# Two-layer modulated trunk: recurrent and state-space mixers with gated FFNs

A Trainium2 kernel in Tile, and a series of changes to it. Each change is traced through the code, then its result is given.

Weights and modulation rows stand in one list, `seq`; the SP queue loads each into a `raw` tile of three slots, and `split_next` either turns a weight into high and low float32r halves or reduces a row to one column of `mod`. `lin_tile` uses three matmuls per 128-wide slice of the contraction, on activations held as a high and a low tile, such as `hhi` and `hlo`, and accumulates in one of eight PSUM banks. The mixers' remaining work is in Python generators, called chains, which `run` steps between matmuls when a model clock says that their inputs are ready and which `force` steps until a condition holds. `Ordered` keeps each engine's instructions in the order of the code, and Tile adds the waits for data and for slots.

## The inputs

The reference program's inputs, by name, type and shape:

~~~text
x: float32 [1, 256, 2048]
c: float32 [1, 2048]
ada_mix_w: float32 [2, 2048, 6144]
ada_mix_b: float32 [2, 6144]
ada_ffn_w: float32 [2, 2048, 6144]
ada_ffn_b: float32 [2, 6144]
hg_w_in: float32 [1, 2048, 7440]
hg_w_out: float32 [1, 2048, 2048]
rwkv_mu: float32 [1, 3328]
rwkv_w0: float32 [1, 1024]
rwkv_w2: float32 [1, 64, 1024]
rwkv_a0: float32 [1, 1024]
rwkv_a2: float32 [1, 64, 1024]
rwkv_g2: float32 [1, 128, 1024]
rwkv_k_k: float32 [1, 1024]
rwkv_k_a: float32 [1, 1024]
rwkv_r_k: float32 [1, 16, 64]
rwkv_ln_w: float32 [1, 1024]
rwkv_ln_b: float32 [1, 1024]
gdn_conv_w: float32 [1, 4, 3072]
gdn_a_log: float32 [1, 8]
gdn_dt_bias: float32 [1, 8]
gdn_norm_w: float32 [1, 128]
ssm_w_in: float32 [1, 2048, 10304]
ssm_conv_w: float32 [1, 4, 6144]
ssm_conv_b: float32 [1, 6144]
ssm_dt_bias: float32 [1, 64]
ssm_a_log: float32 [1, 64]
ssm_d: float32 [1, 64]
ssm_norm_w: float32 [1, 4096]
ssm_w_out: float32 [1, 4096, 2048]
ffn_w1: float32 [2, 2048, 5632]
ffn_w3: float32 [2, 2048, 5632]
ffn_w2: float32 [2, 5632, 2048]
final_norm_w: float32 [2048]
~~~

## The kernel

This version passes the check below. Parts that the changes do not touch are left out, as marked.

~~~python
import math
from contextlib import ExitStack
import numpy as np
import concourse.bass as bass
import concourse.tile as tile
from concourse import mybir
from concourse._compat import with_exitstack
F32 = mybir.dt.float32
F32R = mybir.dt.float32r
AF = mybir.ActivationFunctionType
ALU = mybir.AluOpType
AX = mybir.AxisListType
PSUM = bass.MemoryType.PSUM
DRAM = bass.MemoryType.DRAM
P = 128
T = 256
KT = 16
NH = 44
NHH = 22
EPS = 1e-5
KAPPA = -0.5 * math.exp(-0.5)
_COLS = [
# ... lines 23 to 26 left out
COL = {}
# ... lines 28 to 31 left out
NPRM = _n
_ROWS = [("gal", 8), ("gdt", 8), ("sal", 64), ("sdt", 64)]
ROW = {}
_n = 0
for _k, _w in _ROWS:
    ROW[_k] = _n
    _n += _w
NROW = _n
_CST = [("ident", 128), ("tri", 128), ("gmask", 384), ("lvl", 64 * 3), ("id16", 256),
        ("blk2", 64), ("ones", 128), ("smask", 258)]
CST = {}
_n = 0
for _k, _w in _CST:
    CST[_k] = _n
    _n += _w
NCST = _n
LEVELS = (16, 32, 64)
RAW = 3
HALF = 3
FLIGHT = 3
AHEAD = 0.0
BACKLOG = 2500.0
def _constants():
    c = np.zeros((P, NCST), np.float32)
    i = np.arange(P)
    c[:, CST["ident"]:CST["ident"] + P] = np.eye(P)
    tri = (i[:, None] <= i[None, :]).astype(np.float32)
    c[:, CST["tri"]:CST["tri"] + P] = tri
    strict = (i[:, None] < i[None, :]).astype(np.float32)
    c[:, CST["gmask"]:CST["gmask"] + 384] = np.concatenate([tri, strict, tri], 1)
    for n, b in enumerate(LEVELS):
        cols = [j for j in range(P) if (j // b) % 2 == 0]
        m = np.zeros((P, 64), np.float32)
        for q, j in enumerate(cols):
            m[:, q] = (i // b == j // b + 1)
        c[:, CST["lvl"] + 64 * n:CST["lvl"] + 64 * (n + 1)] = m
    c[:, CST["id16"]:CST["id16"] + 256] = np.eye(16, dtype=np.float32).reshape(1, 256)
    c[:64, CST["blk2"]] = 1.0
    c[64:, CST["blk2"] + 1] = 1.0
    c[:, CST["ones"]:CST["ones"] + P] = 1.0
    sm = np.ones((P, 258), np.float32)
    sm[:, 0] = 0.0
    sm[:, 129] = 0.0
    c[:, CST["smask"]:CST["smask"] + 258] = sm
    return c
def _tiles(w, cols=None):
    k, n = w.shape
    return np.ascontiguousarray(
        w.reshape(k // P, P, n // P, P).transpose(2, 1, 0, 3))
def _percol(v):
    v = np.asarray(v)
    return np.ascontiguousarray(v.reshape(-1, P).T)
def prepare(i):
# ... lines 85 to 112 left out
    for j in range(8):
        for q in range(3):
            order.append(w[:, 1024 * q + P * j:1024 * q + P * (j + 1)])
    for j in range(8):
        for q in range(3):
            o = 3328 + 1024 * q + P * j
            order.append(w[:, o:o + P])
    order.append(w[:, 3328 + 3072:3328 + 4096])
    d["hgin"] = _tiles(np.concatenate(order, 1))
    d["hgout"] = _tiles(i["hg_w_out"][0])
# ... lines 123 to 128 left out
    for g in range(8):
        order += [bb[:, g], cc[:, g], xx[:, g]]
        if g >= 1:
            order.append(zz[:, g - 1])
    order.append(zz[:, 7])
    d["ssin"] = _tiles(np.concatenate(order, 1))
    so = _tiles(i["ssm_w_out"][0])
    d["ssout"] = np.ascontiguousarray(
        so.reshape(16, P, 2, 16, P).transpose(2, 0, 1, 3, 4))
    w13 = [np.stack([_tiles(i["ffn_w1"][l]), _tiles(i["ffn_w3"][l])], 1) for l in range(2)]
    d["w13"] = np.stack(w13)
    w2 = [_tiles(i["ffn_w2"][l]).reshape(16, P, 2, 2, 11, P).transpose(2, 0, 3, 1, 4, 5)
          for l in range(2)]
    d["w2"] = np.ascontiguousarray(np.stack(w2))
    return d
class Clock:
    SEM = 140.0
    def __init__(self):
        self.free, self.wr, self.rd, self.alias, self.mark, self.dma = {}, {}, {}, {}, 0.0, 0.0
        self.last = {}
    def at(self, eng):
        return self.free.get(eng, 0.0)
    @staticmethod
    def n(x):
        r = 1
        for _, k in list(x.ap)[1:]:
            r *= k
        return r
    def keys(self, x):
        b = getattr(x, "bass_ap", None)
        if b is None:
            return []
        q = b.tensor
        name = self.alias.get(q.name, q.name)
        ap = list(b.ap)
        if not name.startswith(("h", "y", "x", "t", "g", "R", "M")) or len(ap) < 2:
            return [name]
        f = 1
        for k in list(q.shape)[1:]:
            f *= k
        o = b.offset % f
        e = o + sum((k - 1) * st for st, k in ap[1:])
        return [(name, z) for z in range(o // 256, e // 256 + 1)]
    def cost(self, i, name):
        e = i.engine
        o = i.outs[0]
        n = max(self.n(x) for x in list(i.outs) + list(i.ins) if getattr(x, "ap", None))
        t = mybir.EngineType
        if e == t.PE:
            nn, m = self.n(o), self.n(i.ins[1])
            if name == "transpose":
                return 109.0
            if i.ins[0].dtype == F32R:
                return max(107.0, 0.425 * nn)
            return max(430.0 if nn < 60 and m > 64 else 214.0 if m > 64 else 121.0, 1.68 * nn)
        if e == t.DVE:
            ps = any(getattr(getattr(x, "bass_ap", None), "tensor", None) is not None
                     and x.bass_ap.tensor.name.startswith("bank") for x in list(i.outs) + list(i.ins))
            if name in ("tensor_scalar", "tensor_copy") and not ps:
                return 65.0 + 0.53 * n
            return (130.0 if name == "scalar_tensor_tensor" else 70.0) + 1.05 * n
        if e == t.Activation:
            return 95.0 + 0.83 * n
        if e == t.Pool:
            return 500.0 if n <= 16 else 120.0 + (4.0 if name == "tensor_scalar" else 2.4) * n
        return 60.0
    def issue(self, i, name):
        e = i.engine
        t = self.at(e)
        dma = "DMA" in type(i).__name__
        for x in i.ins:
            for k in self.keys(x):
                w = self.wr.get(k)
                if w is not None:
                    t = max(t, w[0] + (0.0 if w[1] == e else self.SEM))
        for x in i.outs:
            for k in self.keys(x):
                for d in (self.wr, self.rd):
                    w = d.get(k)
                    if w is not None:
                        t = max(t, w[0] + (0.0 if w[1] == e else self.SEM))
        if dma:
            self.free[e] = t + 470.0
            by = 4 * max(self.n(x) * list(x.ap)[0][1] for x in (i.outs[0], i.ins[0]))
            self.dma = max(self.dma, t + 1300.0) + by / 360.0
            end = self.dma + 950.0
            e = "dma"
        else:
            end = t + self.cost(i, name)
            self.free[e] = end
        for x in i.ins:
            for k in self.keys(x):
                self.rd[k] = max(self.rd.get(k, (0.0, e)), (end, e), key=lambda q: q[0])
        for x in i.outs:
            for k in self.keys(x):
                self.wr[k] = (end, e)
        self.mark = max(self.mark, end)
class Ordered:
    def __init__(self, tc, eng, clock):
        self._tc, self._eng, self._clock = tc, eng, clock
        self._last = clock.last
    def __getattr__(self, name):
        f = getattr(self._eng, name)
        def call(*a, **k):
            n = len(self._tc.nc.cur_bb.bb.instructions)
            r = f(*a, **k)
            for i in self._tc.nc.cur_bb.bb.instructions[n:]:
                p = self._last.get(i.engine)
                if p is not None:
                    self._tc.add_manual_dep(
                        i, p, mybir.DependencyInfo(mybir.DependencyClass.NoSync,
                                                   mybir.DependencyReason.DATA),
                        reason="program order")
                self._last[i.engine] = i.name
# ... lines 243 to 246 left out
    def __init__(self, gen, main, after):
        self.gen, self.main, self.after = gen, main, after
        self.ready, self.done, self.wait = 0.0, False, None
@with_exitstack
def trunk(ctx: ExitStack, tc: tile.TileContext, I, out):
    nc = tc.nc
    clock = Clock()
    V, S, G, PE, SP = (Ordered(tc, e, clock) for e in (nc.vector, nc.scalar, nc.gpsimd, nc.tensor, nc.sync))
    pool = lambda name, bufs=1, **k: ctx.enter_context(tc.tile_pool(name=name, bufs=bufs, **k))
    cp = pool("cp")
    wp = pool("wp")
    mp = pool("mp")
# ... lines 259 to 262 left out
    ET = mybir.EngineType
    def nm(s):
        uid[0] += 1
        return f"{s}_{uid[0]}"
    def mm(out_, lhsT, rhs, start, stop):
        PE.matmul(out_, lhsT, rhs, start=start, stop=stop)
    def tp(out_, in_):
        k = in_.shape[0]
        PE.transpose(out_, in_, ident[0:k, 0:k])
    banks = [pp_.tile([P, 512], F32, name=f"bank{q}") for q in range(8)]
    bname = [b.name if hasattr(b, 'name') else b.tensor.name for b in banks]
    busy = set()
    mine = [[]]
    def bank(keep=False):
        q = min((q for q in range(8) if q not in busy),
                key=lambda q: max(d.get(bname[q], (0.0,))[0] for d in (clock.wr, clock.rd)))
        busy.add(q)
        if not keep:
            mine[-1].append(q)
        return banks[q]
    def release(t):
        busy.discard(next(q for q in range(8) if banks[q] is t))
    def step(c):
        mine.append([])
        m, clock.mark = clock.mark, 0.0
        try:
            c.wait = next(c.gen)
        except StopIteration:
            c.done = True
            chains.remove(c)
        c.ready = max(clock.mark, c.ready)
        clock.mark = m
        busy.difference_update(mine.pop())
    def blocked(c):
        return any(not a.done for a in c.after) or (c.wait is not None and not c.wait())
    def run():
        again = True
        while again:
            again = False
            pe = clock.at(ET.PE)
            for c in list(chains):
                if blocked(c) or c.ready > pe + AHEAD:
                    continue
                if max(clock.at(ET.DVE), clock.at(ET.Activation)) > pe + BACKLOG:
                    return
                step(c)
                again = True
                break
    def spawn(gen, main=False, after=()):
        c = Chain(gen, main, list(after))
        c.ready = clock.at(ET.PE)
        chains.append(c)
        return c
    def force(stop):
        while not stop():
            step(min((c for c in chains if not blocked(c)), key=lambda c: c.ready))
    def start(gen, after=()):
        room(FLIGHT - 1)
        c = spawn(gen, True, after)
        run()
        return c
    def room(n):
        force(lambda: sum(c.main for c in chains) <= n)
    def drain():
        force(lambda: not chains)
    x_in = tc.tile_pool(name="xin", bufs=1, side="right", reuse_waits="tile")
    x0 = x_in.__enter__().tile([P, KT, T], F32, name="xin")
    cst = cp.tile([P, NCST], F32, name="cst")
    prm = cp.tile([P, NPRM], F32, name="prm")
    rows = cp.tile([P, NROW], F32, name="rows")
    silc = cp.tile([P, 2048], F32, name="silc")
    SP.dma_start(silc, I["crow"].to_broadcast([P, 2048]))
    S.dma_start(x0, I["xT"])
    S.dma_start(cst, I["cst"])
    S.dma_start(prm, I["prm"])
    S.dma_start(rows, I["rows"].to_broadcast([P, NROW]))
    S.activation(silc, silc, AF.Silu)
    hhi = cp.tile([P, KT, T], F32R, name="hhi")
    hlo = cp.tile([P, KT, T], F32R, name="hlo")
    h2 = (hhi, hlo)
    def K(name, n=None):
        w = dict(_CST)[name] if n is None else n
        return cst[:, CST[name]:CST[name] + w]
    ident, tri = K("ident"), K("tri")
    ones1 = K("ones", 64)
    def prc(name, j=0, n=1):
        return prm[:, COL[name] + j:COL[name] + j + n]
    def rowc(name):
        o = ROW[name]
        return rows[:, o:o + dict(_ROWS)[name]]
    half_neg = cp.tile([P, 32], F32, name="half_neg")
    G.memset(half_neg, -0.5)
    half_pos = cp.tile([P, 32], F32, name="half_pos")
    G.memset(half_pos, 0.5)
    mod = cp.tile([P, 4, 48], F32, name="mod")
    seq = []
    def plan(weights, adas):
        a, n = list(adas), len(weights)
        per, c = len(a) / max(n, 1), 0.0
        for w in weights:
            seq.append(("w",) + w)
            c += per
            while a and c >= 1.0:
                seq.append(("a",) + a.pop(0))
                c -= 1.0
        seq.extend(("a",) + q for q in a)
    ada_of = lambda l, qs: [(l, q, n) for q in qs for n in range(16)]
    KA, KM = 12, 5
    w_in0 = [(I["hgin"][n], KT) for n in range(59)]
    w_out0 = [(I["hgout"][m, :, 0:KA], KA) for m in range(KM)]
    w_out0 += [(I["hgout"][m, :, KA:KT], KT - KA) for m in range(KM)]
    w_out0 += [(I["hgout"][m], KT) for m in range(KM, 16)]
    w_in1 = [(I["ssin"][n], KT) for n in range(81)]
    w_out1 = [(I["ssout"][h, m], KT) for h in range(2) for m in range(16)]
    def w_ffn(li):
        r = []
        for half in range(2):
            r += [(I["w13"][li, NHH * half + j, q], KT) for j in range(NHH) for q in range(2)]
            r += [(I["w2"][li, half, m, q], 11) for m in range(16) for q in range(2)]
        return r
    plan([], ada_of(0, (1, 0)))
    plan(w_in0 + w_out0, ada_of(0, (2,)) + ada_of(1, (1, 0)))
    plan(w_ffn(0), ada_of(1, (2,)) + ada_of(2, (1, 0, 2)))
    plan(w_in1 + w_out1, ada_of(3, (1, 0)))
    plan(w_ffn(1)[:44], ada_of(3, (2,)))
    plan(w_ffn(1)[44:], [])
    st = {"raw": 0, "item": 0, "off": 0}
    raws, halves = {}, []
    after_ada = {}
    def issue_raw():
        while st["raw"] < len(seq) and st["raw"] < st["item"] + RAW:
            it = seq[st["raw"]]
            raw = wp.tile([P, 2048], F32, tag="raw", name=nm("raw"), bufs=RAW)
            if it[0] == "w":
                SP.dma_start(raw[:, :it[2] * P], it[1])
            else:
                SP.dma_start(raw, I["ada"][it[1], 16 * it[2] + it[3]])
            raws[st["raw"]] = raw
            st["raw"] += 1
    def ada_row(raw, l, q, n):
        pt = cp.tile([P, 2], F32, tag="adap", name=nm("adap"), bufs=4)
        for e in range(2):
            es = slice(1024 * e, 1024 * (e + 1))
            V.tensor_tensor_reduce(raw[:, es], raw[:, es], silc[:, es], 1.0, 0.0, ALU.mult, ALU.add,
                                   pt[:, e:e + 1])
        m = mod[:, l, 16 * q + n:16 * q + n + 1]
        V.scalar_tensor_tensor(m, pt[:, 0:1], prc("adab", 48 * l + 16 * q + n), pt[:, 1:2],
                               ALU.add, ALU.add)
        if q == 1:
            V.tensor_scalar(m, m, 1.0, None, ALU.add)
        if (l, q, n) in after_ada:
            after_ada.pop((l, q, n))()
    def split_next():
        while st["item"] < len(seq):
            issue_raw()
            i = st["item"]
            it, raw = seq[i], raws[i]
            if it[0] == "a":
                ada_row(raw, *it[1:])
                raws.pop(i)
                st["item"] += 1
                continue
            n = min(8, it[2] - st["off"])
            a, b = st["off"] * P, (st["off"] + n) * P
            hi = wp.tile([P, 1024], F32R, tag="whi", name=nm("whi"), bufs=HALF)
            lo = wp.tile([P, 1024], F32R, tag="wlo", name=nm("wlo"), bufs=HALF)
            S.activation(hi[:, :b - a], raw[:, a:b], AF.Copy)
            V.tensor_tensor(lo[:, :b - a], raw[:, a:b], hi[:, :b - a].bitcast(F32), ALU.subtract)
            halves.append((hi, lo, n))
            st["off"] += n
            if st["off"] == it[2]:
                st["off"] = 0
                st["item"] += 1
                raws.pop(i)
            issue_raw()
            return
    def prefetch():
        while len(halves) < HALF - 1 and st["item"] < len(seq):
            split_next()
    def lin_tile(ps, act, kts, first=True, last=True):
        ahi, alo = act
        kts = list(kts)
        done = 0
        while done < len(kts):
            if not halves:
                split_next()
            hi, lo, n = halves.pop(0)
            prefetch()
            for i in range(n):
                kt = kts[done + i]
                wh = hi[:, i * P:(i + 1) * P]
                a, z = first and done + i == 0, last and done + i == len(kts) - 1
                PE.matmul(ps, wh, ahi[:, kt, :], start=a, stop=False)
                PE.matmul(ps, wh, alo[:, kt, :], start=False, stop=False)
                PE.matmul(ps, lo[:, i * P:(i + 1) * P], ahi[:, kt, :], start=False, stop=z)
                if i % 2 == 1:
                    run()
            done += n
    def split(hi, lo, src):
        S.activation(hi, src, AF.Copy)
        V.tensor_tensor(lo, src, hi.bitcast(F32), ALU.subtract)
    def rpow(o, ps, n, scale, eps, expo=half_neg):
        t = mp.tile([P, 32], F32, tag="rpow", name=nm("rpow"), bufs=4)
        V.tensor_scalar(t[:, :n], ps, scale, eps, ALU.mult, ALU.add)
        G.tensor_tensor(o, t[:, :n], expo[:, :n], ALU.pow)
    def bcast_tok(rb, rst):
        for n in range(2):
            mm(rb[:, n * P:(n + 1) * P], rst[:, n:n + 1].to_broadcast([P, P]), ident, True, True)
    sqa = {}
    def sq_add(src, kt):
        sq = mp.tile([P, T], F32, tag="sq", name=nm("sq"), bufs=2)
        S.activation(sq, src, AF.Square)
        if kt == 0:
            sqa["a"] = cp.tile([P, T], F32, tag="sqacc", name=nm("sqacc"), bufs=1)
            V.tensor_copy(sqa["a"], sq)
        else:
            V.tensor_tensor(sqa["a"], sqa["a"], sq, ALU.add)
    def rstd_x():
        ps = bank(True)
        for n in range(2):
            mm(ps[:, 64 * n:64 * n + 64], sqa["a"][:, n * P:(n + 1) * P], ones1, True, True)
        r = cp.tile([P, 2], F32, tag="rstd", name=nm("rstd"), bufs=2)
        rpow(r, ps[:, 0:128:64], 2, 1.0 / 2048, EPS)
        release(ps)
        rb = bank(True)
        bcast_tok(rb, r)
        return rb
    def scaled(l, t, x, kt):
        G.tensor_scalar(t[:, kt, :], x[:, kt, :], mod[:, l, 16 + kt:17 + kt], None, ALU.mult)
    def shifted(l, u, kt):
        sh = mod[:, l, kt:kt + 1]
        S.activation(hhi[:, kt, :], u, AF.Identity, bias=sh)
        V.scalar_tensor_tensor(hlo[:, kt, :], u, sh, hhi[:, kt, :].bitcast(F32), ALU.add, ALU.subtract)
    def norm_mod(l, t):
        rb = rstd_x()
        for kt in range(KT):
            V.tensor_tensor(t[:, kt, :], t[:, kt, :], rb[:, :T], ALU.mult)
            shifted(l, t[:, kt, :], kt)
        release(rb)
    def out_tile(l, m, ps, x, nxt=None):
        V.scalar_tensor_tensor(x[:, m, :], ps[:, 0:T], mod[:, l, 32 + m:33 + m], x[:, m, :],
                               ALU.mult, ALU.add)
        release(ps)
        if nxt is not None:
            sq_add(x[:, m, :], m)
            if nxt[0] < 4:
                scaled(nxt[0], nxt[1], x, m)
    def ffn(l, x, t):
        with tc.tile_pool(name=f"ffn{l}", bufs=1, reuse_waits="tile") as fp:
            ghi = fp.tile([P, NHH, T], F32R, name=f"ghi{l}")
            glo = fp.tile([P, NHH, T], F32R, name=f"glo{l}")
            for half in range(2):
                for jj in range(NHH):
                    ps = bank(True)
                    for q in range(2):
                        lin_tile(ps[:, q * T:(q + 1) * T], h2, range(KT))
                    s = fp.tile([P, T], F32, tag="fs", name=nm("fs"), bufs=2)
                    g = fp.tile([P, T], F32, tag="fg", name=nm("fg"), bufs=2)
# ... lines 521 to 524 left out
                for m in range(16):
                    ps = bank(True)
                    for q in range(2):
                        lin_tile(ps[:, 0:T], (ghi, glo), range(11 * q, 11 * q + 11), q == 0, q == 1)
                    out_tile(l, m, ps, x, (l + 1, t) if half == 1 else None)
    WB = [11]
    def work(mx, n=T):
        return mx.tile([P, 260], F32, tag="w", name=nm("w"), bufs=WB[0])[:, :n]
    def keeper(mx, two, three=()):
        def t(s, n=T):
            if s in two:
                return mx.tile([P, 512], F32, tag="d", name=nm("d" + s), bufs=7)[:, :n]
            if n <= 16:
                return mx.tile([P, 16], F32, tag="s" + s, name=nm("s" + s), bufs=4)[:, :n]
            return work(mx, n)
        return t
    ring, lane = [0], []
    MS = P * P + P
    scrA = [dr.tile([4 * MS], F32, name=f"scrA{q}") for q in range(FLIGHT)]
    scrU = [dr.tile([4 * MS], F32, name=f"scrU{q}") for q in range(FLIGHT)]
    def diag(q):
        return q.rearrange("(l r) -> l r", r=MS // 8)[:, 0:16 * P].rearrange(
            "l (s c) -> l s c", c=P)[:, :, 0:16]
    def flat(q):
        return q.rearrange("(m r) -> m r", m=4)[:, 0:P * P].rearrange("m (p c) -> p m c", p=P)
    m3 = lambda q: q.rearrange("p (m c) -> p m c", m=4)
    def tri_inverse(zt, ip, nAT, res):
        U = ip.tile([P, 512], F32, tag="U", name=nm("U"), bufs=FLIGHT)
        Tm = ip.tile([P, 512], F32, tag="Tm", name=nm("Tm"), bufs=2)
        res.append(U)
        r = ring[0] % FLIGHT
        ring[0] += 1
        yield
        SP.dma_start(flat(scrA[r]), m3(nAT))
        yield lambda: not lane
        lane.append(1)
        L = ip.tile([32, 256], F32, tag="La", name=nm("La"), bufs=1)
        W = ip.tile([32, 256], F32, tag="Wa", name=nm("Wa"), bufs=1)
        X = ip.tile([32, 256], F32, tag="Xa", name=nm("Xa"), bufs=1)
# ... lines 564 to 566 left out
        for s_ in range(15):
            sh = [32, s_ + 1, 15 - s_]
            G.tensor_tensor(x3[:, 0:s_ + 1, s_ + 1:], w3[:, 0:s_ + 1, s_:s_ + 1].to_broadcast(sh),
                            l3[:, s_:s_ + 1, s_ + 1:].to_broadcast(sh), ALU.mult)
            G.tensor_tensor(w3[:, 0:s_ + 1, s_ + 1:], w3[:, 0:s_ + 1, s_ + 1:],
                            x3[:, 0:s_ + 1, s_ + 1:], ALU.add)
            yield
        yield
        SP.dma_start(diag(scrU[r]), w3)
        lane.pop()
        yield
        SP.dma_start(m3(U), flat(scrU[r]))
# ... lines 579 to 581 left out
        for n, b in enumerate(LEVELS):
            ev = lambda t: t.rearrange("p (q e b) -> p q e b", e=2, b=b)[:, :, 0, :]
            od = lambda t: t.rearrange("p (q e b) -> p q e b", e=2, b=b)[:, :, 1, :]
            cm = lambda t: t.rearrange("p (q b) -> p q b", b=b)
            ps = bank()
            for m in range(4):
                mm(cm(ps[:, 64 * m:64 * m + 64]), nAT[:, P * m:P * m + P], ev(Tm[:, P * m:P * m + P]),
                   True, True)
            Z = zt[n]
            lm = cst[:, CST["lvl"] + 64 * n:CST["lvl"] + 64 * (n + 1)].rearrange("p (q b) -> p q b", b=b)
            m4 = lambda t: t.rearrange("p (m q) b -> p m q b", m=4)
            lm = lm.unsqueeze(1).to_broadcast([P, 4, 64 // b, b])
            V.tensor_tensor(m4(ev(Z)), m4(cm(ps[:, 0:256])), lm, ALU.mult)
# ... lines 595 to 609 left out
    def softplus(o, v, n, sp):
        t = lambda s: work(sp, n)
        a, e, s, q, p = t("a"), t("e"), t("s"), t("q"), t("p")
        V.scalar_tensor_tensor(a, v, -1.0, v, ALU.mult, ALU.max)
        S.activation(e, a, AF.Exp, scale=-1.0)
        V.tensor_scalar(s, e, 2.0, None, ALU.add)
# ... lines 616 to 623 left out
        V.tensor_scalar(p, p, 2.0, None, ALU.mult)
        V.scalar_tensor_tensor(o, v, 0.0, p, ALU.max, ALU.add)
    pads = {}
    def pad_tiles(mx, name, shape, n, zero):
        pads[name] = [[mx.tile(shape, F32, name=f"{name}{q}") for q in range(n)], 0]
        for q in pads[name][0]:
            G.memset(zero(q), 0.0)
    def pad(name):
        p = pads[name]
        p[1] += 1
        return p[0][p[1] % len(p[0])]
    def conv_silu(mx, ps, items):
        tl = []
        for o, src, w, bias in items:
            c, y = pad("pad"), work(mx)
            S.activation(c[:, 3:], src, AF.Copy)
            if bias is None:
                S.activation(y, src, AF.Copy, scale=w[3])
            else:
                S.activation(y, src, AF.Identity, scale=w[3], bias=bias)
            tl.append((c, y))
        release(ps)
        yield
# ... lines 647 to 651 left out
        for (o, src, w, bias), (c, y) in zip(items, tl):
            th.append(work(mx))
            S.activation(th[-1], y, AF.Tanh, scale=0.5)
        yield
        for (o, src, w, bias), (c, y), z in zip(items, tl, th):
            V.scalar_tensor_tensor(o, z, 1.0, y, ALU.add, ALU.mult)
    def taps(wname, i, n):
        return [prc(wname, q * n + i) for q in range(4)]
    def tok_proj(n, mx):
        ps = bank(True)
        lin_tile(ps[:, 0:T], h2, range(KT))
        f = work(mx)
        S.activation(f[0:n, :], ps[0:n, 0:T], AF.Copy)
        release(ps)
        return f
    def tok_major(f, n):
        o = bank()
        for c in range(2):
            tp(o[:, c * n:(c + 1) * n], f[0:n, c * P:(c + 1) * P])
        return o
    n2 = lambda q: q.rearrange("p (n t) -> p n t", n=2)
    xg = {}
    def open_x(name, src=None):
        xg[name] = tc.tile_pool(name=name, bufs=1, side="right", reuse_waits="tile")
        x = xg[name].__enter__().tile([P, KT, T], F32, name=name)
        if src is not None:
            SP.dma_start(x, src)
        return x
    def close_x(name):
        xg[name].__exit__(None, None, None)
    def layer0():
        with tc.tile_pool(name="y0", bufs=1, reuse_waits="tile") as yp:
            ymix = yp.tile([P, KT, T], F32, name="ymix0")
            with tc.tile_pool(name="mi0", bufs=1, reuse_waits="tile") as ip, \
                    tc.tile_pool(name="mx0", bufs=1, reuse_waits="tile") as mx:
                need = mixer0(ymix, mx, ip)
                force(lambda: all(c.done for c in need))
                for kt in range(KA):
                    split(hhi[:, kt, :], hlo[:, kt, :], ymix[:, kt, :])
# ... lines 691 to 698 left out
            for m in range(16):
                if m < KM:
                    ps = pss[m]
                    lin_tile(ps[:, 0:T], h2, range(KA, KT), False, True)
                else:
                    ps = bank(True)
                    lin_tile(ps[:, 0:T], h2, range(KT))
                out_tile(0, m, ps, x, (1, t))
        return x, t
    def mixer0(ymix, mx, ip):
        zt = []
        for b in LEVELS:
            z = ip.tile([P, 512], F32, name=f"z0_{b}")
            G.memset(z, 0.0)
            zt.append(z)
        for q in range(FLIGHT):
            SP.dma_start(flat(scrU[q]), m3(zt[0]))
            for z in (scrU[q], scrA[q]):
                SP.dma_start(z.rearrange("(m r) -> m r", m=4)[:, P * P:], zt[0][0:4, 0:P])
        pad_tiles(mx, "pad", [P, T + 3], 4, lambda q: q[:, 0:3])
        pad_tiles(mx, "thw", [P, 258], 2, lambda q: n2(q)[:, :, 0:1])
        pad_tiles(mx, "S0", [P, P], FLIGHT, lambda q: q)
        pre = mx.tile([P, 26 + 16 + 8], F32, name="pre0")
        omu, hw0, ha0, hka = pre[:, :26], pre[:, 26:34], pre[:, 34:42], pre[:, 42:50]
# ... lines 723 to 726 left out
        oka = mx.tile([P, 8], F32, name="oka")
        V.tensor_scalar(oka, prc("ka", 0, 8), -0.5, 1.0, ALU.mult, ALU.add)
        def lin(ps):
            lin_tile(ps, h2, range(KT))
        def shift(o, ps, muc):
            t = pad("pad")[:, 2:]
            S.activation(t[:, 1:], ps, AF.Copy, scale=prc("mu", muc))
            V.scalar_tensor_tensor(o, ps, omu[:, muc:muc + 1], t[:, 0:T], ALU.mult, ALU.add)
        g0 = {"done": set(), "gate": set()}
        gates = spawn(gdn_gates(mx, tok_proj(16, mx), g0))
        ps = bank(True)
        lin(ps[:, 0:T])
        lin(ps[:, T:2 * T])
        la = mx.tile([P, T], F32, name="la")
        lg = mx.tile([P, T], F32, name="lg")
        low = spawn(low_rank(ps, shift, la, lg))
        need = []
        for j in range(8):
            lora = mx.tile([P, 3, P], F32, tag="lora", name=nm("lora"), bufs=FLIGHT + 1)
# ... lines 746 to 750 left out
            lin(ps2[:, 0:T])
            need.append(start(rwkv_pair(j, ps, ps2, shift, la, lg, lora, (hw0, ha0, hka, oka), mx, ip, zt,
                                        ymix), [low]))
        for j in range(4):
            room(FLIGHT - 1)
            big = mx.tile([P, 2, 3, T], F32, tag="big", name=nm("gqkv"), bufs=FLIGHT)
            cv = [gates]
            for i in range(2):
# ... lines 759 to 762 left out
                lin(ps[:, T:2 * T])
                cv.append(spawn(conv_silu(mx, ps, [
                    (q[:, 0, :], ps[:, T:2 * T], taps("gcw", 8 + h, 24), None),
                    (q[:, 1, :], ps[:, 0:T], taps("gcw", h, 24), None)])))
                ps2 = bank(True)
                lin(ps2[:, 0:T])
                cv.append(spawn(conv_silu(mx, ps2, [
                    (q[:, 2, :], ps2[:, 0:T], taps("gcw", 16 + h, 24), None)])))
            c = start(gdn_pair(j, big, g0, mx, ip, zt, ymix), cv)
            if 8 + 2 * j < KA:
                need.append(c)
        for j in range(4):
            ps = bank(True)
            for i in range(2):
                lin(ps[:, i * T:(i + 1) * T])
            c = spawn(z_gate(j, ps, g0, mx, ymix))
            if 8 + 2 * j < KA:
                need.append(c)
        return need
    def low_rank(ps, shift, la, lg):
        shift(la, ps[:, 0:T], 24)
        shift(lg, ps[:, T:2 * T], 25)
        release(ps)
        yield
        S.activation(la[0:64, :], la[0:64, :], AF.Tanh)
        S.activation(lg, lg, AF.Tanh, scale=0.5)
        V.tensor_scalar(lg, lg, 0.5, 0.5, ALU.mult, ALU.add)
    def z_gate(j, ps, g0, mx, ymix):
# ... lines 791 to 794 left out
        for i in range(2):
            h = 2 * j + i
            y = ymix[:, 8 + h, :]
            z = th[i] if h in g0["done"] else y
            V.scalar_tensor_tensor(z, th[i], 1.0, ps[:, i * T:(i + 1) * T], ALU.add, ALU.mult)
            if h in g0["done"]:
                V.tensor_tensor(y, y, z, ALU.mult)
            else:
                g0["gate"].add(h)
        release(ps)
    def rwkv_pair(j, ps, ps2, shift, la, lg, lora, hp, mx, ip, zt, ymix):
        hw0, ha0, hka, oka = hp
        t = keeper(mx, ("AQ", "tok"))
        jc = slice(j, j + 1)
        r, k, v = t("r"), t("k"), t("v")
        shift(r, ps[:, 0:T], j)
# ... lines 811 to 830 left out
        E = t("E", 258)
# ... lines 832 to 839 left out
        AQ = t("AQ", 512)
# ... lines 841 to 857 left out
        for n in range(2):
            ns = slice(n * P, (n + 1) * P)
            mm(ps_s[:, 64 * n:64 * n + 64], sq[:, ns], K("blk2"), True, True)
            mm(ps_s[:, 128 + 64 * n:192 + 64 * n], rk[:, ns], K("blk2"), True, True)
# ... lines 862 to 872 left out
        nAT = ip.tile([P, 512], F32, tag="nAT", name=nm("nAT"), bufs=FLIGHT)
        GM = mx.tile([P, 2, 3, T], F32, tag="big", name=nm("GM"), bufs=FLIGHT)
        GM = GM.rearrange("p a b t -> p (a b t)").rearrange("p (m c) -> p m c", m=4)
# ... lines 876 to 888 left out
        U = res[0]
        S0 = pad("S0")
        ps_y = bank(True)
        for n in range(2):
# ... lines 893 to 900 left out
            R, SA = t("R", P), t("SA", P)
# ... lines 902 to 956 left out
    def gdn_gates(mx, fm, g0):
        t = lambda s, n=16: mx.tile([P, n], F32, name="gg" + s)
# ... lines 959 to 981 left out
        scr = dr.tile([16, P], F32, name="gscr")
# ... lines 983 to 993 left out
    def gdn_pair(j, big, g0, mx, ip, zt, ymix):
        beta, ngcc, egc, negc, wse, scr = g0["g"]
        t = keeper(mx, ("sq", "R", "QK", "kt"))
        nAT = ip.tile([P, 512], F32, tag="nAT", name=nm("nAT"), bufs=FLIGHT)
        R, QK, kt = t("R", 512), t("QK", 512), t("kt", 256)
        st_ = []
        for i in range(2):
# ... lines 1001 to 1003 left out
            E = t("E")
# ... lines 1005 to 1054 left out
        U = res[0]
# ... lines 1056 to 1131 left out
    def layer1(x):
        with tc.tile_pool(name="y1", bufs=1, reuse_waits="tile") as yp:
            ymix = yp.tile([P, 32, T], F32, name="ymix1")
            with tc.tile_pool(name="mx1", bufs=1, reuse_waits="tile") as mx:
# ... lines 1136 to 1144 left out
            with tc.tile_pool(name="yo1", bufs=1, reuse_waits="tile") as fp:
                yhi = fp.tile([P, KT, T], F32R, name="yhi1")
                ylo = fp.tile([P, KT, T], F32R, name="ylo1")
# ... lines 1148 to 1154 left out
    def mixer1(ymix, mx):
        WB[0] = 10
        pad_tiles(mx, "pad", [P, T + 3], 3, lambda q: q[:, 0:3])
        t1 = lambda s, n: mx.tile([P, n], F32, name="s1" + s)
        pre = [t1(s, n) for s, n in (("hdt", 128), ("nac", 128), ("wsd", 64))]
        scr = dr.tile([P, P], F32, name="sscr")
        prev = spawn(ssd_steps(mx, tok_proj(64, mx), pre, scr))
        t = lambda s, n=T, b=1, tag=None: mx.tile([P, n], F32, tag="m" + (tag or s), name=nm("m" + s), bufs=b)
        def gate(g):
            yg = [ymix[:, 4 * g + i, :] for i in range(4)]
            acc = t("gsa", b=2)
            cs = [ssd[g]]
            for i2 in range(2):
                ps = bank(True)
                for i in range(2):
                    lin_tile(ps[:, i * T:(i + 1) * T], h2, range(KT))
                cs.append(spawn(gate_part(ps, yg[2 * i2:2 * i2 + 2], acc, i2), after=cs))
            ends.append(spawn(gate_end(g, yg, acc), after=cs[1:]))
# ... lines 1173 to 1188 left out
        def gate_end(g, yg, acc):
            pst = bank()
            for n in range(2):
                mm(pst[:, 64 * n:64 * n + 64], acc[:, n * P:(n + 1) * P], ones1, True, True)
            r = t("gr", 2, 2)
            rpow(r, pst[:, 0:128:64], 2, 1.0 / 512, 4 * EPS)
            yield
            rb = bank()
            bcast_tok(rb, r)
            for i in range(4):
                V.scalar_tensor_tensor(yg[i], yg[i], prc("snw", 4 * g + i), rb[:, 0:T],
                                       ALU.mult, ALU.mult)
# ... lines 1201 to 1247 left out
    def softplus_row(o, u, mx):
        softplus(o, u, 128, mx)
    def ssd_group(g, bT, cT, xs, pre, t, ymix):
# ... lines 1251 to 1253 left out
        M = t("ar", 2048, 1)
# ... lines 1255 to 1333 left out
    def first(kt):
        def f():
            scaled(0, t0, x0, kt)
            V.tensor_tensor(t0[:, kt, :], t0[:, kt, :], rb0[:, :T], ALU.mult)
        return f
# ... lines 1339 to 1358 left out
    for kt in range(KT):
        o = mp.tile([P, T], F32, tag="fin", name=nm("fin"), bufs=2)
# ... lines 1361 to 1363 left out
def kernel(**inputs):
    import concourse.bacc as bacc
    from concourse.bass_utils import run_bass_kernel_spmd
    d = prepare(inputs)
    nc = bacc.Bacc("TRN2", target_bir_lowering=False, num_devices=1)
    aps = {k: nc.dram_tensor("in_" + k, v.shape, F32, kind="ExternalInput").ap() for k, v in d.items()}
    out = nc.dram_tensor("out_0", (P, KT, T), F32, kind="ExternalOutput").ap()
    with tile.TileContext(nc) as tc:
        trunk(tc, aps, out)
    r = run_bass_kernel_spmd(nc, [{"in_" + k: v for k, v in d.items()}], core_ids=[0])
    y = r.results[0]["out_0"]
    return np.ascontiguousarray(y.transpose(1, 0, 2).reshape(2048, T).T)[None]
~~~

## The check

Each version is built for the chip and then run in the instruction-level simulator with its race detector on. The run must end, and the outputs must be finite and agree with the reference within bounds. A version can fail by a data race (a PSUM bank conflict among them), a semaphore race, a deadlock, NaN or inf, wrong values, a read of memory that it has not written, or a refusal by the build. The simulator fills memory that was never written with NaN and refuses most reads of bytes that still belong to an earlier tile. Tile gives a tile its slot at its first write; tiles of one tag take their slots in the order in which the code first writes them, while other ready work may be reordered; a deadlock over slots is found when the kernel is built.

## Change 1, to the kernel above

This one passes the check and is taken as given; a later change starts from it.

~~~diff
--- before.py
+++ after.py
@@ -405,6 +405,17 @@
             es = slice(1024 * e, 1024 * (e + 1))
             V.tensor_tensor_reduce(raw[:, es], raw[:, es], silc[:, es], 1.0, 0.0, ALU.mult, ALU.add,
                                    pt[:, e:e + 1])
+        ada_sum(pt, l, q, n)
+    def ada_slow(raw, l, q, n):
+        pt = cp.tile([P, 2], F32, tag="adap", name=nm("adap"), bufs=4)
+        for e in range(2):
+            es = slice(1024 * e, 1024 * (e + 1))
+            G.tensor_tensor(raw[:, es], raw[:, es], silc[:, es], ALU.mult)
+            yield
+            S.activation(raw[:, es], raw[:, es], AF.Copy, accum_out=pt[:, e:e + 1])
+        yield
+        ada_sum(pt, l, q, n)
+    def ada_sum(pt, l, q, n):
         m = mod[:, l, 16 * q + n:16 * q + n + 1]
         V.scalar_tensor_tensor(m, pt[:, 0:1], prc("adab", 48 * l + 16 * q + n), pt[:, 1:2],
                                ALU.add, ALU.add)
~~~

## Change 2, to the kernel above

~~~diff
--- before.py
+++ after.py
@@ -49,7 +49,7 @@
 RAW = 3
 HALF = 3
 FLIGHT = 3
-AHEAD = 0.0
+AHEAD = 200.0
 BACKLOG = 2500.0
 def _constants():
     c = np.zeros((P, NCST), np.float32)
@@ -410,8 +410,6 @@
                                ALU.add, ALU.add)
         if q == 1:
             V.tensor_scalar(m, m, 1.0, None, ALU.add)
-        if (l, q, n) in after_ada:
-            after_ada.pop((l, q, n))()
     def split_next():
         while st["item"] < len(seq):
             issue_raw()
~~~

The change raises `AHEAD` from 0.0 to 200.0 and removes the two lines of `ada_row` that pop and call entries of `after_ada`. Two things are to be checked: whether chains stepped earlier by `run` still find a free bank and their inputs already written, and whether every callback registered in `after_ada` is still called, so that `t0` is written before it is read.

`AHEAD` stands in one test, `c.ready > pe + AHEAD`, so 200.0 lets `run` step a chain up to 200 modelled nanoseconds earlier. The same line still skips a chain for which `blocked(c)` holds. `bank` takes only banks outside `busy`, and `step` hands back those taken without `keep`. This place leaves no operand unwritten.

`plan([], ada_of(0, (1, 0)))` puts 32 rows at the head of `seq`. `split_next` passes them in one loop by `continue` and returns only after it has split the first half of the first weight. `first(kt)` and layer 0's `shifted` need `mod` columns that `ada_row` writes inside this loop, and `after_ada.pop((l, q, n))()` was the hand-over to them.

Without it the loop writes 32 columns and no activation: the callbacks stay in the dictionary, and `t0` and then `hhi` get no values. The `split(hhi[:, kt, :], hlo[:, kt, :], ymix[:, kt, :])` in `layer0` stands after `mixer0`. In `mixer0`, `tok_proj(16, mx)` reaches `PE.matmul(ps, wh, ahi[:, kt, :], start=a, stop=False)` and reads `hhi` never written. On a chip the product would be of whatever those bytes held.

Verdict: it reads memory that it has not written, or goes out of bounds.

Result: the version read memory that it had not written, or went out of bounds.

~~~text
RuntimeError: Attempt to read data for sbuf tensor hhi_91 (id: 11) accessed memory that's uninitialized
~~~

## Change 3, on top of change 1

~~~diff
--- before.py
+++ after.py
@@ -142,7 +142,14 @@
     d["w2"] = np.ascontiguousarray(np.stack(w2))
     return d
 class Clock:
-    SEM = 140.0
+    @staticmethod
+    def lag(a, b):
+        t = mybir.EngineType
+        if a == b:
+            return 0.0 if a == t.PE else 120.0
+        if b == t.PE:
+            return 260.0
+        return 200.0 if a == t.PE else 150.0
     def __init__(self):
         self.free, self.wr, self.rd, self.alias, self.mark, self.dma = {}, {}, {}, {}, 0.0, 0.0
         self.last = {}
@@ -200,13 +207,13 @@
             for k in self.keys(x):
                 w = self.wr.get(k)
                 if w is not None:
-                    t = max(t, w[0] + (0.0 if w[1] == e else self.SEM))
+                    t = max(t, w[0] + self.lag(w[1], e))
         for x in i.outs:
             for k in self.keys(x):
                 for d in (self.wr, self.rd):
                     w = d.get(k)
                     if w is not None:
-                        t = max(t, w[0] + (0.0 if w[1] == e else self.SEM))
+                        t = max(t, w[0] + self.lag(w[1], e))
         if dma:
             self.free[e] = t + 470.0
             by = 4 * max(self.n(x) * list(x.ap)[0][1] for x in (i.outs[0], i.ins[0]))
@@ -382,15 +389,16 @@
         return r
     plan([], ada_of(0, (1, 0)))
     plan(w_in0 + w_out0, ada_of(0, (2,)) + ada_of(1, (1, 0)))
-    plan(w_ffn(0), ada_of(1, (2,)) + ada_of(2, (1, 0, 2)))
-    plan(w_in1 + w_out1, ada_of(3, (1, 0)))
+    plan(w_ffn(0), ada_of(1, (2,)) + ada_of(2, (1, 0, 2)) + ada_of(3, (1, 0)))
+    plan(w_in1 + w_out1, [])
     plan(w_ffn(1)[:44], ada_of(3, (2,)))
     plan(w_ffn(1)[44:], [])
-    st = {"raw": 0, "item": 0, "off": 0}
-    raws, halves = {}, []
+    st = {"raw": 0, "item": 0, "off": 0, "freed": 0}
+    raws, halves, late, known = {}, [], [], set()
+    SLOW = {(0, 2), (1, 0), (1, 1)}
     after_ada = {}
     def issue_raw():
-        while st["raw"] < len(seq) and st["raw"] < st["item"] + RAW:
+        while st["raw"] < len(seq) and st["raw"] - st["freed"] < RAW:
             it = seq[st["raw"]]
             raw = wp.tile([P, 2048], F32, tag="raw", name=nm("raw"), bufs=RAW)
             if it[0] == "w":
@@ -413,6 +421,7 @@
             G.tensor_tensor(raw[:, es], raw[:, es], silc[:, es], ALU.mult)
             yield
             S.activation(raw[:, es], raw[:, es], AF.Copy, accum_out=pt[:, e:e + 1])
+        free_raw()
         yield
         ada_sum(pt, l, q, n)
     def ada_sum(pt, l, q, n):
@@ -421,18 +430,30 @@
                                ALU.add, ALU.add)
         if q == 1:
             V.tensor_scalar(m, m, 1.0, None, ALU.add)
-        if (l, q, n) in after_ada:
-            after_ada.pop((l, q, n))()
+        known.add((l, q, n))
+    def modc(l, q, n):
+        force(lambda: (l, q, n) in known)
+        return mod[:, l, 16 * q + n:16 * q + n + 1]
     def split_next():
         while st["item"] < len(seq):
             issue_raw()
             i = st["item"]
+            force(lambda: st["raw"] > i)
             it, raw = seq[i], raws[i]
             if it[0] == "a":
-                ada_row(raw, *it[1:])
                 raws.pop(i)
                 st["item"] += 1
+                if it[1:3] in SLOW:
+                    spawn(ada_slow(raw, *it[1:]))
+                else:
+                    ada_row(raw, *it[1:])
+                    free_raw()
+                    late.append(it[1:])
+                    if len(late) > 1 and late[-2] in after_ada:
+                        after_ada.pop(late[-2])()
                 continue
+            if late and late[-1] in after_ada:
+                after_ada.pop(late[-1])()
             n = min(8, it[2] - st["off"])
             a, b = st["off"] * P, (st["off"] + n) * P
             hi = wp.tile([P, 1024], F32R, tag="whi", name=nm("whi"), bufs=HALF)
@@ -445,8 +466,11 @@
                 st["off"] = 0
                 st["item"] += 1
                 raws.pop(i)
-            issue_raw()
+                free_raw()
             return
+    def free_raw():
+        st["freed"] += 1
+        issue_raw()
     def prefetch():
         while len(halves) < HALF - 1 and st["item"] < len(seq):
             split_next()
@@ -499,9 +523,9 @@
         bcast_tok(rb, r)
         return rb
     def scaled(l, t, x, kt):
-        G.tensor_scalar(t[:, kt, :], x[:, kt, :], mod[:, l, 16 + kt:17 + kt], None, ALU.mult)
+        G.tensor_scalar(t[:, kt, :], x[:, kt, :], modc(l, 1, kt), None, ALU.mult)
     def shifted(l, u, kt):
-        sh = mod[:, l, kt:kt + 1]
+        sh = modc(l, 0, kt)
         S.activation(hhi[:, kt, :], u, AF.Identity, bias=sh)
         V.scalar_tensor_tensor(hlo[:, kt, :], u, sh, hhi[:, kt, :].bitcast(F32), ALU.add, ALU.subtract)
     def norm_mod(l, t):
@@ -511,7 +535,7 @@
             shifted(l, t[:, kt, :], kt)
         release(rb)
     def out_tile(l, m, ps, x, nxt=None):
-        V.scalar_tensor_tensor(x[:, m, :], ps[:, 0:T], mod[:, l, 32 + m:33 + m], x[:, m, :],
+        V.scalar_tensor_tensor(x[:, m, :], ps[:, 0:T], modc(l, 2, m), x[:, m, :],
                                ALU.mult, ALU.add)
         release(ps)
         if nxt is not None:
~~~

The change spawns `SLOW` rows as `ada_slow` chains, counts released `raw` tiles in `freed`, reads `mod` through `modc`, defers callbacks through `late`, puts `lag` in place of `SEM`, and alters the plans. Two things are to be checked: whether `free_raw` admits a load only after a `raw` tile's last use is issued, and whether each `force` always has an unblocked chain that can meet its condition.

A weight's `raw` is read by its one or two splits, a fast row's by `ada_row`, a `SLOW` row's by the multiplies and sums of `ada_slow`. `free_raw()` stands after a weight's last split, after `ada_row(raw, *it[1:])` and after the loop over `e`. `issue_raw` loads only while `st["raw"] - st["freed"] < RAW`, so a fourth load waits for a slot whose last use is already issued.

When `force(lambda: st["raw"] > i)` has to act, three tiles below `i` are unfreed. Weights and fast rows below `i` were freed when passed, so these are `SLOW` rows. Their chains have no `after` and yield None, so they are never blocked, and a few steps reach `free_raw`.

For `modc`, a fast row enters `known` inside `ada_row`, before its deferred callback. The fast rows of the later plans stand no later among the weights than before the change, when the same reads already needed their columns. The 48 `SLOW` rows lie among 80 weights: (0, 2) ends after weight 27, (1, 1) after 54, (1, 0) after 80. `out_tile(0, 0, ...)` follows weight 65. `norm_mod` for layer 1 follows weight 80, when `prefetch`, two halves ahead, has spawned the last row. Each `force` finds its chain.

Verdict: it passes the check.

Result: the version passed the check.

## Change 4, on top of change 3

~~~diff
--- before.py
+++ after.py
@@ -49,7 +49,7 @@
 RAW = 3
 HALF = 3
 FLIGHT = 3
-AHEAD = 0.0
+AHEAD = 200.0
 BACKLOG = 2500.0
 def _constants():
     c = np.zeros((P, NCST), np.float32)
@@ -523,9 +523,9 @@
         bcast_tok(rb, r)
         return rb
     def scaled(l, t, x, kt):
-        G.tensor_scalar(t[:, kt, :], x[:, kt, :], modc(l, 1, kt), None, ALU.mult)
+        G.tensor_scalar(t[:, kt, :], x[:, kt, :], mod[:, l, 16 + kt:17 + kt], None, ALU.mult)
     def shifted(l, u, kt):
-        sh = modc(l, 0, kt)
+        sh = mod[:, l, kt:kt + 1]
         S.activation(hhi[:, kt, :], u, AF.Identity, bias=sh)
         V.scalar_tensor_tensor(hlo[:, kt, :], u, sh, hhi[:, kt, :].bitcast(F32), ALU.add, ALU.subtract)
     def norm_mod(l, t):
~~~

The change raises `AHEAD` to 200.0 and has `scaled` and `shifted` index `mod` directly, while `out_tile` keeps `modc`. Two things are to be checked: whether `ada_sum` has been issued for every (1, 0) and (1, 1) row before `shifted` and `scaled` read its column, and whether at most four `pt` tiles of tag `adap` are live between first write and `ada_sum`.

`scaled` and `shifted` now index `mod` without `force`, so `run` or another `force` must already have stepped each row to `ada_sum`. The second plan spreads 48 rows over 80 weights. The (1, 1) rows end after weight 54, and `scaled` first reads them after weight 65. Row (1, 0, 15) stands behind weight 80, that of `m` 15. `prefetch` keeps two halves ready, so the row is spawned when weight 80's first half is popped.

Eight `run` calls remain, over 48 matmuls of 108.8, which is 5222 by `Clock` when no matmul has to wait. Counted from weight 79's last matmul, `scaled` for `m` 14 leaves Pool no earlier than 200 + 399 + 150 + 1144 = 1893. The two multiplies of `ada_slow` queue behind it at 2578 each, so its third step is ready no earlier than 7048, beyond 5222 + 200. `norm_mod` steps no chain, and `shifted` reads `mod[:, l, kt:kt + 1]` with `l` 1 and `kt` 15 unwritten.

A `pt` tile holds one of four `adap` slots from its first `accum_out` to `ada_sum`. A shortage there would supply no column.

Verdict: it reads memory that it has not written, or goes out of bounds.

Result: the version read memory that it had not written, or went out of bounds.

~~~text
RuntimeError: Attempt to read data for sbuf tensor mod_97 (id: 15) accessed memory that's uninitialized
~~~

## Change 5, on top of change 3

~~~diff
--- before.py
+++ after.py
@@ -49,7 +49,7 @@
 RAW = 3
 HALF = 3
 FLIGHT = 3
-AHEAD = 0.0
+AHEAD = 200.0
 BACKLOG = 2500.0
 def _constants():
     c = np.zeros((P, NCST), np.float32)
@@ -535,7 +535,7 @@
             shifted(l, t[:, kt, :], kt)
         release(rb)
     def out_tile(l, m, ps, x, nxt=None):
-        V.scalar_tensor_tensor(x[:, m, :], ps[:, 0:T], modc(l, 2, m), x[:, m, :],
+        V.scalar_tensor_tensor(x[:, m, :], ps[:, 0:T], mod[:, l, 32 + m:33 + m], x[:, m, :],
                                ALU.mult, ALU.add)
         release(ps)
         if nxt is not None:
~~~

The change raises `AHEAD` to 200.0 and has `out_tile` index `mod` directly, while `scaled` and `shifted` keep `modc`. Two things are to be checked: whether the `ada_slow` chain of each (0, 2) row has issued `ada_sum` before `out_tile` reads that column, and whether the `force` calls left in `modc` complete every (1, 0) and (1, 1) row before its column is read.

The (0, 2) rows are the first 16 of 48 rows spread over 80 weights, so the last stands after weight 27. `out_tile(0, 0, ...)` reads after weight 65. The 32 weights up to 59 alone bring 256 `run` calls and 32 × 48 matmuls of 108.8, about 167 microseconds by `Clock`. An `ada_slow` chain is never blocked and takes four steps, with two multiplies of 2578 and two sums of 945. The larger `AHEAD` lets `run` take steps earlier, while `blocked` and `busy` still bind. Short of a `BACKLOG` return, `run` keeps stepping until no unblocked chain is ready by `pe + AHEAD`. A `BACKLOG` return does not last, because the next splits queue on the same engines and move the PE clock past them. `ada_sum` is issued long before the read. Kind-2 rows of other layers go through `ada_row` at once, and each stands in `seq` before the first weight of its `out_tile`.

The last (1, 1) row stands behind weight 54, so all are spawned before `scaled` reads after 65. Row (1, 0, 15) is spawned when weight 80's first half is popped, ahead of `norm_mod` for layer 1. Where a key is missing from `known`, `force` steps finite generators, among them that unblocked chain, until `ada_sum` adds it. Each column's write precedes its read.

Verdict: it passes the check.

Result: the version passed the check.
